# A change to a kernel

A Trainium2 kernel in raw Bass. Each change is traced through the code before it is run; then its result is given, and at the end why.

## The inputs

From the reference program:

~~~python
D_MODEL = 2048
BATCH = 1
SEQ = 256
DEPTH = 1
N_ATT_HEADS = 8
HEAD_DIM = 128
ATT_WIDTH = N_ATT_HEADS * HEAD_DIM
DILATED_PATTERNS = ((128, 1), (512, 4), (2048, 16))
ATT_BLOCK = 128
N_SGU_GROUPS = 8
SGU_WIDTH = 1024
SGU_GROUP_DIM = SGU_WIDTH // N_SGU_GROUPS
SGU_CHUNK = 128
N_BRANCHES = 2
BRANCH_WIDTH = 1024
IN_COLS = 3 * ATT_WIDTH + 2 * SGU_WIDTH + N_BRANCHES * D_MODEL
N_REL_BUCKETS = 32
REL_MAX_DISTANCE = 2048
N_EXPERTS = 16
N_EXPERT_GROUPS = 4
EXPERTS_PER_GROUP = N_EXPERTS // N_EXPERT_GROUPS
TOP_K = 2
D_EXPERT = 1024
DEEPNORM_ALPHA = (2 * DEPTH) ** 0.25
DEEPNORM_BETA = (8 * DEPTH) ** -0.25
LN_EPS = 1e-5
N_MOD = 6
kernel_name = "hybrid_dilated_sgu_grouped_moe_deepnorm"
_drawn_inputs = setup_inputs
def setup_inputs(seed: int = 0) -> dict:
    key = jax.random.key(seed)
    ks = jax.random.split(key, 24)
    nrm = lambda k, shape, s: jax.random.normal(k, shape, jnp.float32) * s
    D, L = D_MODEL, DEPTH
    return {
        'x': nrm(ks[0], (BATCH, SEQ, D), 1.0),
        'c': nrm(ks[1], (BATCH, D), 1.0),
        'rel_bias': nrm(ks[2], (N_REL_BUCKETS, N_ATT_HEADS), 0.5),
        'router_w': nrm(ks[3], (D, N_EXPERTS), D ** -0.5),
        'router_b': nrm(ks[4], (N_EXPERTS,), 0.01),
        'ada_w': nrm(ks[5], (L, D, N_MOD * D), D ** -0.5),
        'ada_b': nrm(ks[6], (L, N_MOD * D), 0.02),
        'w_in': nrm(ks[7], (L, D, IN_COLS), D ** -0.5),
        'sgu_ln_g': 1.0 + nrm(ks[8], (L, SGU_WIDTH), 0.02),
        'sgu_ln_b': nrm(ks[9], (L, SGU_WIDTH), 0.02),
        'sgu_w': nrm(ks[10], (L, N_SGU_GROUPS, SGU_CHUNK, SGU_CHUNK), SGU_CHUNK ** -0.5),
        'sgu_b': 1.0 + nrm(ks[11], (L, N_SGU_GROUPS, SGU_CHUNK), 0.02),
        'w_branch': nrm(ks[12], (L, N_BRANCHES, BRANCH_WIDTH, D), BRANCH_WIDTH ** -0.5),
        'w_out': nrm(ks[13], (L, D, D), DEEPNORM_BETA * D ** -0.5),
        'ln1_g': 1.0 + nrm(ks[14], (L, D), 0.02),
        'ln1_b': nrm(ks[15], (L, D), 0.02),
        'ln2_g': 1.0 + nrm(ks[16], (L, D), 0.02),
        'ln2_b': nrm(ks[17], (L, D), 0.02),
        'exp_w_gate': nrm(ks[18], (L, N_EXPERTS, D, D_EXPERT), D ** -0.5),
        'exp_w_up': nrm(ks[19], (L, N_EXPERTS, D, D_EXPERT), D ** -0.5),
        'exp_w_down': nrm(ks[20], (L, N_EXPERTS, D_EXPERT, D), DEEPNORM_BETA * D_EXPERT ** -0.5),
    }
def setup_inputs(seed=0):
    import zlib
    import numpy as np
    out = dict(_drawn_inputs(seed))
    spreads = {}
    factors = {'router_b': 8.0,
     'sgu_ln_g': 3.626,
     'sgu_ln_b': 8.0,
     'sgu_b': 3.578,
     'ln2_g': 2.903,
     'ln2_b': 2.827}
    for name, (base, spread) in spreads.items():
        noise = np.random.default_rng([zlib.crc32(name.encode()), seed]).standard_normal(out[name].shape)
        drawn = base * np.exp(spread * noise) if base else spread * noise
        out[name] = __import__('jax').numpy.asarray(drawn.astype(out[name].dtype))
    for name, factor in factors.items():
        out[name] = (out[name] * factor).astype(out[name].dtype)
    return out
~~~

## The kernel

This version passes the check below. Parts that the changes do not touch are left out, as marked.

~~~python
from contextlib import ExitStack
import concourse.bass as bass
from concourse import mybir
F32 = mybir.dt.float32
I32 = mybir.dt.int32
ALU = mybir.AluOpType
ACT = mybir.ActivationFunctionType
AX_X = mybir.AxisListType.X
P = 128
D = 2048
T = 256
TT = T // P
# ... lines 13 to 16 left out
NE = 16
# ... lines 18 to 26 left out
SLOT = KC * UW
CAP = 64
EXTRA = {1: (64, 32, 2), 2: (96, 32, 3), 3: (128, 64, 4), 4: (192, 64, 7)}
GRP = 4
# ... lines 31 to 72 left out
for _i, (_kind, _j) in list(enumerate(W_UNITS))[BY_ROWS:]:
    for _m in range(4 if _kind == "branch" else 2):
        for _h in range(2):
            SCHEDULE.append(("part", _i, _m, _h))
# ... lines 77 to 88 left out
def expert_at(g, le):
    return le % GRP * GRP + g + le // GRP
# ... lines 91 to 95 left out
    a = 2 * rounds(x) + 1
    return {"oneT": a, "h0": a + 1, "t0": a + 2, "h1": a + 3, "t1": a + 4, "y0": a + 5, "s0": a + 6, "y1": a + 7,
            "all": a + 8}[event]
def act_count(x, event):
    a = rounds(x) + 1
    return {"oneT": a, "h0": a + 1, "t0": a + 2, "h1": a + 3, "all": a + 4}[event]
def dve_count(x, event):
    a = 2 * rounds(x) + 1
    return {"tokens": a, "h0": a + 1, "h1": a + 2, "y0": a + 3, "s0": a + 4, "y1": a + 5, "all": a + 6}[event]
SUM_BANKS = (6, 7, 2, 3)
# ... lines 106 to 115 stand in the diff
BANK_JOBS = 2 + 2 * GRP
ADD_JOB = (0, 1, 3, 4, 5, 6, 8, 9)
GATHER_JOB = (7, 2)
def add_job(g, of, q, last):
    return g * BANK_JOBS + 1 + ADD_JOB[2 * of + q] - (last and of == GRP - 1)
def gather_job(g, pair):
    return g * BANK_JOBS + 1 + GATHER_JOB[pair] - (0 if pair else BANK_JOBS) if pair or g else 0
def program(nc, x_tok_d, x_T_d, c_T_d, rel_bias_d, router_w_d, router_b_d, ada_w_d, ada_b_d, ada_bT_d, w_in_d,
            sgu_g_d, sgu_b_d, sgu_wT_d, sgu_bias_d, w_branch_d, w_out_d, ln1_g_d, ln1_b_d, ln2_g_d, ln2_b_d,
            w_up_gate_d, w_down_d, square_d, slots_d, buckets_d, out_d):
    with ExitStack() as ctx:
        def sb(name, cols, dt=F32, parts=P):
            return ctx.enter_context(nc.sbuf_tensor(name, [parts, cols], dt))
        def sem(name):
            return ctx.enter_context(nc.semaphore(name))
        ring = sb("ring", RING * SLOT)
        region_a = sb("region_a", KC * T)
# ... lines 133 to 143 left out
        work = sb("work", 1024)
# ... lines 145 to 156 left out
        router_w = region_g[:, 3840:3840 + KC * NE]
        counts = sb("counts", NE, I32)
        psum = [ctx.enter_context(nc.psum_tensor(f"bank{i}", [P, 512], F32)) for i in range(8)]
        def slot(n):
            return ring[:, (n % RING) * SLOT:(n % RING + 1) * SLOT]
        ident = square[:, 0:P]
        upper = square[:, P:2 * P]
        xmT = region_a[:, :].rearrange("p (k t) -> p k t", t=T)
        acc = region_a[:, :].rearrange("p (a d) -> p a d", a=TT)
# ... lines 166 to 179 left out
        gating_bias = work[:, :]
        biased = [work2[:, 0:512], work2[:, 512:1024]]
        ln1g, ln1b = region_e[:, :], region_d[:, :]
        ln2g, ln2b = region_g[:, 0:D], region_g[:, D:2 * D]
        xx = [None] + [t[:, a:a + KC * n].rearrange("p (k s) -> p k s", s=n)
                       for t, a, n in ((region_c, 0, 32), (region_c, 512, 32), (region_c, 1024, 64), (region_d, 0, 64))]
        hot = region_e[:, 0:TT * GRP * CAP].rearrange("p (a e s) -> p a e s", a=TT, e=GRP)
        hotw = region_e[:, 512:768].rearrange("p (a n) -> p a n", a=TT)
        hotx = region_e[:, 768:896].rearrange("p (a s) -> p a s", a=TT)
        hotwx = region_e[:, 896:1152].rearrange("p (a n) -> p a n", a=TT)
        passing = region_e[:, 1152:1664]
        back = [t[:, a:a + T].rearrange("p (a t) -> p a t", a=TT)
                for t, a in [(region_d, 1024 + T * r) for r in range(4)] + [(region_e, 1664)]]
# ... lines 193 to 198 stand in the diff
        tmp = [work[:, 0:512], work[:, 512:1024]]
        prob = [work2[:, 0:384], work2[:, 384:768]]
        ada_rows = sb("ada_rows", 2 * UW)
        back0 = [back[0], ada_rows[:, 0:T].rearrange("p (a t) -> p a t", a=TT)]
        pT = region_g[:, 2048:2048 + 2 * 3 * P]
        pTs = [pT[:, 0:3 * P], pT[:, 3 * P:]]
        ada_row = [ada_rows[:, 0:UW], ada_rows[:, UW:]]
        att_o = small[:, 0:16]
        nmax2 = [att_o[:, 0:2], att_o[:, 2:4]]
        rsum2 = [att_o[:, 4:6], att_o[:, 6:8]]
# ... lines 209 to 213 left out
        lmv = small[:, 208:212].rearrange("p (a s) -> p a s", s=2)
        lrstd = small[:, 212:214]
        router_b = small[:, 216:232]
        lgT = work[0:NE, 0:T]
# ... lines 218 to 248 left out
        first_out = sem("first_chunk_taken_dve")
# ... lines 250 to 256 left out
        s_ln2 = sem("ln2_loaded")
        s_toed = sem("toeplitz_stored")
        s_toe = sem("toeplitz_loaded")
        s_out = sem("out_stored")
# ... lines 261 to 297 left out
        l_var = sem("ln_var_ready")
        l_std = sem("ln_std_ready")
# ... lines 300 to 312 left out
        hotw_ready = sem("hotw_ready")
        t_full = sem("turned_full")
        t_taken = sem("turned_taken")
        m_full = [sem(f"bank{b}_full") for b in SUM_BANKS]
        m_taken = [sem(f"bank{b}_taken") for b in SUM_BANKS]
        h_full = sem("h_full")
        h_silu = sem("h_silu")
        hid_ready = sem("hid_ready")
        y_full = sem("y_full")
        y_ready = sem("y_ready")
# ... lines 323 to 329 stand in the diff
            v_part = region_b[:, :] if odd else slot(n)[:, 0:8 * UW]
            z_part = region_d[:, :] if odd else slot(n)[:, 8 * UW:12 * UW]
            return v_part.rearrange("p (u kn) -> p u kn", u=2), z_part.rearrange("p (u kn) -> p u kn", u=1)
        def half_loaded(eng, n, h):
            if n in ODD_ROWS:
                eng.wait_ge(odd_rows[h], 16 * (ODD_ROWS.index(n) + 1))
            else:
                eng.wait_ge(loaded[n % RING][h], 16 * fills(n))
        def e_half_loaded(eng, g, t, h):
            i, use = place_of(t, h), (2 * t + h) // E_PLACES
# ... lines 340 to 362 left out
        def _(sp):
            def first_condition(c):
                cols = slice(c * KC * P, (c + 1) * KC * P)
                for m in (SC1, SH1):
                    sp.dma_start(slot(AT["ada", ADA_UNITS.index((m, 0))])[:, cols], ada_w_d[m * 4][:, cols])\
                      .then_inc(first_ada[c], 16)
            def first_row(c):
                for dst, kind, width in zip(row_parts(AT["rows", 0]), ("v", "z"), (2, 1)):
                    first, cols = IN_COL[kind] // UW, slice(c * UW, (c + 1) * UW)
                    sp.dma_start(dst[:, :, cols], w_in_d[first:first + width, :, cols].rearrange("u p n -> p u n"))\
                      .then_inc(first_rows[c], 16)
            def x_part(r):
                cols = slice(r * 4 * T, (r + 1) * 4 * T)
                sp.dma_start(region_a[:, cols], x_T_d[:, cols]).then_inc(s_xT[r], 16)
            def store_bias_rows():
                sp.wait_ge(s_toer, 1)
                rows = toe_row.rearrange("h (o j) -> h o j", o=1).to_broadcast([H, P, TOE])
                sp.dma_start(toe_dram[:, :, :], rows).then_inc(s_toed, 16)
            def load_bias():
                sp.wait_ge(s_toed, 16)
                blocks = bass.AP(toe_dram[:, :, :].tensor, P - 1, [[TOE - 1, P], [P * TOE, H], [1, T]])
                sp.dma_start(toep, blocks).then_inc(s_toe, 16)
            def load_gating():
                sp.dma_start(sgu_wT[:, :], sgu_wT_d).then_inc(s_sguw, 16)
                sp.dma_start(sgu_g, sgu_g_d.to_broadcast([P, G * P])).then_inc(s_sgubc, 16)
                sp.dma_start(sgu_b, sgu_b_d.to_broadcast([P, G * P])).then_inc(s_sgubc, 16)
                sp.dma_start(gating_bias, sgu_bias_d.to_broadcast([P, G * P])).then_inc(s_sgubc, 16)
            def load_router():
                sp.dma_start(slots[:, :], slots_d).then_inc(s_router, 16)
                sp.dma_start(router_w[:, :], router_w_d).then_inc(s_router, 16)
                sp.dma_start(router_b, router_b_d.to_broadcast([P, NE])).then_inc(s_router, 16)
            def load_unit_half(n, h):
# ... lines 395 to 405 left out
                sp.dma_start(slot(n)[:, half], src[:, half]).then_inc(loaded[n % RING][h], 16)
            after_unit = {BY_ROWS + 1: store_bias_rows, BY_ROWS + 2: load_gating, BY_ROWS + 3: load_bias,
                          BY_ROWS + 4: load_router}
            sp.dma_start(cT[:, :], c_T_d).then_inc(s_c, 16)
# ... lines 410 to 417 left out
            sp.wait_ge(first_mm, 2)
# ... lines 419 to 421 left out
            sp.wait_ge(ada_mm, 2)
            load_unit_half(RING, 1)
            load_unit_half(RING + 1, 1)
            for n, (kind, i) in list(enumerate(STREAM))[RING + 2:]:
                if kind != "rows":
                    unit_used(sp, n - RING)
                if kind == "rows":
                    for part, (dst, kind, width) in enumerate(zip(row_parts(n), ("v", "z"), (2, 1))):
                        if i >= 2:
                            sp.wait_ge(rows_used, 2 * (i - 2) + part + 1)
                        landed = odd_rows[part] if n in ODD_ROWS else loaded[n % RING][part]
                        first = IN_COL[kind] // UW
                        rows = w_in_d[first:first + width, :, i * 4 * UW:(i + 1) * 4 * UW]
                        sp.dma_start(dst, rows.rearrange("u p kn -> p u kn")).then_inc(landed, 16)
# ... lines 436 to 442 left out
            def load_half(g, t, h):
                e, s = expert_at(g, t // E_UNITS), t % E_UNITS
                part = slice(h * SLOT // 2, (h + 1) * SLOT // 2)
                src = w_up_gate_d[bass.ds(e, 1), s, :, part] if s < 4 else w_down_d[bass.ds(e, 1), s - 4, :, part]
                sp.dma_start(expert_half(t, h), src.rearrange("o p n -> p (o n)")).then_inc(expert_landed(t, h), 16)
            def half_multiplied(g, t, h):
                ne, s = g * GRP + t // E_UNITS, t % E_UNITS
                if (s, h) in ((1, 1), (3, 1)):
                    sp.wait_ge(h_full, ne * 2 + (s + 1) // 2)
                elif h == 1 and s >= 4:
                    sp.wait_ge(y_full, ne * 2 + s - 3)
                else:
                    sp.wait_ge(half_used, ne * HALVES + HALF_NO[s, h] + 1)
                sp.sem_inc(slot_freed, 1)
            for t in range(RING):
                unit_used(sp, NFRONT + t - RING)
                for h in range(2):
                    load_half(0, t, h)
            sp.wait_ge(lg_full, TT)
            load_half(0, RING, 0)
            with sp.Fori(0, NE // GRP - 1) as g:
                for i in range(E_PLACES, TURN_HALVES):
                    half_multiplied(g, (i - E_PLACES) // 2, (i - E_PLACES) % 2)
                    load_half(g, i // 2, i % 2)
                for i in (E_PLACES - 1, *range(E_PLACES - 1)):
                    half_multiplied(g, LAST_USE[i] // 2, LAST_USE[i] % 2)
                    load_half(g, GRP * E_UNITS + i // 2, i % 2)
            for i in range(E_PLACES, TURN_HALVES):
                half_multiplied(NE // GRP - 1, (i - E_PLACES) // 2, (i - E_PLACES) % 2)
                load_half(NE // GRP - 1, i // 2, i % 2)
            half_multiplied(NE // GRP - 1, LAST_USE[E_PLACES - 1] // 2, LAST_USE[E_PLACES - 1] % 2)
            sp.dma_start(ln2g, ln2_g_d.to_broadcast([P, D])).then_inc(s_ln2, 16)
            sp.dma_start(ln2b, ln2_b_d.to_broadcast([P, D])).then_inc(s_ln2, 16)
# ... lines 476 to 482 stand in the diff
        def _(pool):
            pool.memset(eps[:, :], EPS).then_inc(s_ones, 1)
            pool.memset(ones[:, :], 1.0).then_inc(s_ones, 1)
            pool.memset(cond_pad[:, :], 0.0).then_inc(s_pad, 1)
            pool.memset(ada_bias[:, :], 0.0).then_inc(s_biaspad, 1)
            pool.wait_ge(s_sguw, 16)
            w3 = sgu_wT[:, :].rearrange("p (g t) -> p g t", g=G)
            pool.affine_select(out=w3, in_=w3, compare_op=ALU.is_ge, fill=0.0, base=0,
                               pattern=[[0, G], [1, P]], channel_multiplier=-1).then_inc(causal, 1)
        def sum_bank(x, a, c):
# ... lines 493 to 540 left out
        def gather_pair(pe, g, pair):
            pe.wait_ge(hot_ready, g + 1)
            for b in range(len(SUM_BANKS)):
                pe.wait_ge(m_taken[b], gather_job(g, pair) + 1)
                for kk in range(4):
                    k = 4 * b + kk
                    for a in range(TT):
                        last = nc.tensor.matmul(psum[SUM_BANKS[b]][:, kk * P:(kk + 1) * P], x1[:, a, k * P:(k + 1) * P],
# ... lines 549 to 551 left out
        def pair_due(g, le):
            if le == 1:
                return g, 1
            if le == GRP - 1 and g < NE // GRP - 1:
                return g + 1, 0
            return None
        def expert_pe(pe, mm, g, le, xs):
            ne = g * GRP + le
            last_turn = g == NE // GRP - 1
# ... lines 561 to 584 left out
            def turn(src, blocks=2):
                for b in range(blocks):
                    last = nc.tensor.transpose(psum[5][:, b * P:(b + 1) * P], src[:, b * P:(b + 1) * P], ident)
# ... lines 588 to 592 left out
            def add_up(of, q):
                pe.wait_ge(y_ready, (g * GRP + of) * 2 + 3 + q)
                if q == 0:
                    pe.wait_ge(extras_added, g * GRP + of + 1)
                for a in range(TT):
                    for c in range(2):
                        b = 2 * a + c
                        pe.wait_ge(m_taken[b], add_job(g, of, q, last_turn) + 1)
                        scatter(psum[SUM_BANKS[b]][:, :], back0[of % 2], 0, ysb[q], c, a).then_inc(m_full[b], 1)
            def turn_weights():
                pe.wait_ge(hotw_ready, ne + 1)
                pe.wait_ge(t_taken, ne * 3 + 1)
                turn(hotw.rearrange("p a n -> p (a n)")).then_inc(t_full, 1)
                pe.wait_ge(t_taken, ne * 3 + 2)
            def extra(sec):
                def run(x):
# ... lines 609 to 629 left out
                    elif sec == "turn":
                        for q in range(R):
# ... lines 632 to 635 left out
                            for i in range(4):
                                last = nc.tensor.transpose(own[:, i * P:(i + 1) * P], passing[:, i * P:(i + 1) * P],
                                                           ident)
# ... lines 639 to 656 left out
                    elif sec == "turn E":
                        pe.wait_ge(xd, d("h1"))
                        pe.wait_ge(t_taken, ne * 3 + 3)
# ... lines 660 to 683 left out
            if le % 2 == 0 and not xs:
                for b in range(len(SUM_BANKS)):
                    pe.wait_ge(m_taken[b], gather_job(g, le // 2) + 2)
            if xs:
# ... lines 688 to 692 left out
                for b in range(len(SUM_BANKS)):
                    pe.wait_ge(m_taken[b], add_job(g, le, 0, last_turn) + 1)
# ... lines 695 to 702 left out
            if len(xs) == 1:
                extra("gather")(1)
                pe.wait_ge(y_ready, ne * 2 + 1)
# ... lines 706 to 709 left out
            elif len(xs) == 2:
                extra("gather")(1)
                pe.wait_ge(y_ready, ne * 2 + 1)
# ... lines 713 to 720 left out
            elif xs:
                pe.wait_ge(y_ready, ne * 2 + 1)
# ... lines 723 to 727 left out
            else:
                pe.wait_ge(y_ready, ne * 2 + 1)
# ... lines 730 to 743 left out
            pe.wait_ge(y_ready, ne * 2 + 2)
# ... lines 745 to 764 left out
            pe.wait_ge(t_taken, ne * 3 + 3)
# ... lines 766 to 785 left out
            pe.wait_ge(t_taken, ne * 3 + 4)
# ... lines 787 to 795 left out
            if not xs and le == GRP - 1 and not last_turn:
# ... lines 797 to 801 left out
            early = le == GRP - 1 and not xs
# ... lines 803 to 807 left out
            if le == GRP - 1:
# ... lines 809 to 815 left out
        def _(pe):
            def mm(out, lhsT, rhs, start, stop):
                return nc.tensor.matmul(out, lhsT, rhs, start=start, stop=stop)
            def ada_step(a):
# ... lines 820 to 830 left out
                if m in (G1, G2):
                    last = mm(psum[7][:, :], ones[:, :], src, True, True)
                else:
                    for c in range(4):
                        last = mm(psum[7][:, c:c + 1], src[:, c * P:(c + 1) * P], ones[:, 0:1], True, True)
# ... lines 836 to 864 left out
            def first_step(c):
# ... lines 866 to 869 left out
                if c > 0:
                    pe.wait_ge(first_out, c)
                for half in range(2):
                    last = mm(psum[7][:, half:half + 1], ada_row[c % 2][:, half * P:(half + 1) * P], ones[:, 0:1],
# ... lines 874 to 878 left out
            def first_rows_part(c, jobs):
                wv, wz = row_parts(AT["rows", 0])
                for i, m in jobs:
                    w = wz[:, 0, c * UW:(c + 1) * UW] if i == 2 else wv[:, i, c * UW:(c + 1) * UW]
                    last = mm(psum[job_bank(JOB[i, m])][:, :], xmT[:, c, m * P:(m + 1) * P], w, c == 0, False)
# ... lines 884 to 888 left out
            mm(psum[5][0:H, 0:TOE], rel[:, :], buckets, True, True).then_inc(s_toep, 1)
# ... lines 890 to 909 left out
            for r in range(1, 4):
                half_loaded(pe, AT["rows", r], 0)
                wv, wz = row_parts(AT["rows", r])
                for i in range(BY_ROWS):
                    w = (wz[:, 0, :] if i == 2 else wv[:, i, :]).rearrange("p (k n) -> p k n", k=4)
                    for m in range(TT):
# ... lines 916 to 921 left out
                        for kk in range(4):
                            if i == 0 and m == 0:
                                pe.wait_ge(xm_ready, 4 * r + kk + 1)
                            last = mm(psum[job_bank(JOB[i, m])][:, :], xmT[:, 4 * r + kk, m * P:(m + 1) * P],
# ... lines 926 to 932 left out
            def part(i, m, h):
# ... lines 934 to 950 left out
                if kind == "branch":
                    src = attT if h == 0 else uT
                    for k in range(8):
                        last = mm(bank[:, h * T:(h + 1) * T], w[:, 8 * h + k, m * P:(m + 1) * P], src[:, k, :],
                                  k == 0, k == 7)
                elif by_rows:
                    src = mixT if kind == "out" else xmT
                    for k in range(8 * h, 8 * h + 8):
                        last = mm(bank[:, :], src[:, k, m * P:(m + 1) * P], w[:, k, :], k == 0, k == KC - 1)
                else:
                    c = 2 * m + h
                    for k in range(KC):
                        if c == 0 and k == 8:
                            half_loaded(pe, n, 1)
                        last = mm(bank[:, h * T:(h + 1) * T], w[:, k, c * P:(c + 1) * P], xmT[:, k, :],
# ... lines 966 to 968 left out
            def att(s):
                if s < H:
# ... lines 971 to 974 left out
                    mm(psum[4][:, 0:P], qT[:, s, 0:P], kT[:, s, 0:P], True, True)
                    mm(psum[4][:, P:3 * P], qT[:, s, P:T], kT[:, s, :], True, True).then_inc(sc_full, 1)
                if 1 <= s <= H:
# ... lines 978 to 981 left out
                    for b in range(3):
                        last = nc.tensor.transpose(psum[5][:, b * P:(b + 1) * P], pr[:, b * P:(b + 1) * P], ident)
                    last.then_inc(pt_full, 1)
                if s >= 2:
# ... lines 986 to 990 left out
                    mm(psum[6][:, 0:T], v[:, 0, h * P:(h + 1) * P], ptb[:, 0:T], True, False)
                    mm(psum[6][:, P:T], v[:, 1, h * P:(h + 1) * P], ptb[:, T:3 * P], False, True).then_inc(o_full, 1)
            def mix(m):
# ... lines 994 to 1003 left out
                for q in range(4):
                    grp = 4 * (m % 2) + q
                    out = bank[:, q * P:(q + 1) * P]
                    last = mm(out, zv[:, a, grp * P:(grp + 1) * P], sgu_wT[:, grp * P:(grp + 1) * P], True, True)
                last.then_inc(mix_full, 1)
            def turn_x1(a, m):
# ... lines 1010 to 1012 left out
                for kk in range(4):
                    k = 4 * m + kk
                    last = nc.tensor.transpose(psum[4 + m][:, kk * P:(kk + 1) * P], x1[:, a, k * P:(k + 1) * P], ident)
                last.then_inc(xt_full, 1)
            def logits(a, m):
# ... lines 1018 to 1021 left out
                for k in range(4 * m, 4 * m + 4):
                    last = mm(psum[a][0:NE, 0:P], router_w[:, k * NE:(k + 1) * NE], hmT[:, k, a * P:(a + 1) * P],
# ... lines 1024 to 1026 left out
            for step in SCHEDULE:
                if step == ("part", NW - 1, 1, 1):
                    for m in range(3):
                        turn_x1(0, m)
                if step[0] == "part":
                    part(*step[1:])
# ... lines 1033 to 1049 left out
            for a in range(TT):
                last = nc.tensor.transpose(psum[4][:, a * NE:(a + 1) * NE], lgT[:, a * P:(a + 1) * P], ident[0:NE, 0:NE])
            last.then_inc(lg_turned, 1)
            pe.wait_ge(mask_ready, 1)
            mm(psum[5][:, 0:NE], upper, mask[:, 0:NE], True, True)
            mm(psum[5][:, NE:2 * NE], ones[:, :], mask[:, 0:NE], True, False)
            mm(psum[5][:, NE:2 * NE], upper, mask[:, NE:2 * NE], False, True)
            mm(psum[5][:, 2 * NE:3 * NE], ones[:, :], mask[:, 0:NE], True, False)
            mm(psum[5][:, 2 * NE:3 * NE], ones[:, :], mask[:, NE:2 * NE], False, True).then_inc(place_full, 1)
            pe.wait_ge(routed, 1)
            kinds = [mybir.EngineType.PE]
            pe.addr_align(bass.FETCH_BLOCK_INSTRUCTIONS, offset=LOOP_SLOT, max_nops=0)
            nc.br("pe_experts", engines=kinds)
            with nc.body("pe_experts", valid_engines=kinds):
                asked = []
                large_announced[0] = pe.mark_branch_hint_location()
                gather_pair(pe, 0, 0)
                for g in range(NE // GRP):
                    for le in range(GRP):
                        e = expert_at(g, le)
                        count = pe.value_load(counts[0:1, e:e + 1], min_val=0, max_val=T)
                        here = few_tokens(pe, f"pe{g}_{le}", count, lambda xs: expert_pe(pe, mm, g, le, xs),
                                          large_announced.get(g) if le == 0 else None)
# ... lines 1073 to 1078 stand in the diff
        def take_pair(act, g, pair):
            for b in range(len(SUM_BANKS)):
                act.wait_ge(m_full[b], gather_job(g, pair) + 1)
                for kk in range(4):
                    k = 4 * b + kk
                    ins = act.activation(xe[:, k, pair * P:(pair + 1) * P], psum[SUM_BANKS[b]][:, kk * P:(kk + 1) * P],
                                         ACT.Identity, scale=modcol[:, 2 * KC + k:2 * KC + k + 1],
                                         bias=modcol[:, 3 * KC + k:3 * KC + k + 1])
                ins.then_inc(m_taken[b], 1)
        def expert_act(act, g, le, xs):
            ne = g * GRP + le
            def take_turned(x, j):
                C = strips(x)
                out = hidT[x][:, 4 * j:4 * j + 4, :].rearrange("p (c a) s -> p a c s", c=C)
                return act.activation(out, psum[5][:, 0:4 // C * P].rearrange("p (a c s) -> p a c s", a=4 // C, c=C),
                                      ACT.Copy)
            def extra(sec):
                def run(x):
# ... lines 1097 to 1102 left out
                    if sec == "A":
                        for q in range(rounds(x)):
                            act.wait_ge(xp, ne * pe_count(x, "all") + 2 * q + 1)
                            act.activation(passing, own[:, :], ACT.Copy).then_inc(xa, 1)
                        act.wait_ge(xp, p("oneT"))
                        act.activation(back[x].rearrange("p a t -> p (a t)"), psum[5][:, 0:2 * P], ACT.Copy)\
# ... lines 1109 to 1123 left out
            def take_weights():
                act.wait_ge(t_full, ne * 3 + 1)
                act.activation(back0[le % 2].rearrange("p a t -> p (a t)"), psum[5][:, 0:2 * P], ACT.Copy)\
                   .then_inc(t_taken, 1)
# ... lines 1128 to 1132 left out
            for j, (one, two) in enumerate((("B", "C"), ("D", "E"))):
# ... lines 1134 to 1140 left out
                take_turned(0, j).then_inc(t_taken, 1)
# ... lines 1142 to 1147 left out
        def _(act):
# ... lines 1149 to 1162 left out
            for c in range(4):
# ... lines 1164 to 1169 left out
                ins = act.activation(ada_row[c % 2][:, 0:2 * P], psum[6][:, 0:2 * P], ACT.Copy)
# ... lines 1171 to 1174 left out
                if c == 0:
                    act.wait_ge(s_toep, 1)
                    act.activation(toe_row, psum[5][0:H, 0:TOE], ACT.Copy).then_inc(s_toer, 1)
            for a in range(2, ADA_FIRST):
# ... lines 1179 to 1182 left out
                act.activation(ada_row[a % 2], psum[6][:, :], ACT.Copy).then_inc(ada_acc, 1)
            def evict(i, m):
# ... lines 1185 to 1190 left out
                if kind == "q":
                    ins = act.activation(qT[:, chunk:chunk + 2, :], pair, ACT.Copy)
                elif kind == "k":
                    ins = act.activation(kT[:, chunk:chunk + 2, :], pair, ACT.Copy)
                elif kind == "v":
                    ins = act.activation(v[:, m, j * UW:(j + 1) * UW], src, ACT.Copy)
# ... lines 1197 to 1208 left out
            def ada_take(a):
                m, j = ADA_UNITS[a]
                act.wait_ge(ada_sum, a + 1)
                if m == G1:
                    ins = act.activation(g1b[:, j * UW:(j + 1) * UW], psum[7][:, :], ACT.Copy)
                elif m == G2:
                    c, q = j % 2, j // 2
                    half = slice(64 * c, 64 * c + 64)
                    act.activation(g2x[half, q * UW:(q + 1) * UW], psum[7][half, :], ACT.Copy)
                    for i in range(2):
                        strip = slice(64 * c + 32 * i, 64 * c + 32 * i + 32)
                        ins = act.activation(g2n[strip, q * 256:(q + 1) * 256], psum[7][strip, i * 256:(i + 1) * 256],
                                             ACT.Copy)
                else:
                    col = (2 if m == SC2 else 3) * KC + 4 * j
                    ins = act.activation(modcol[:, col:col + 4], psum[7][:, 0:4], ACT.Copy)
                ins.then_inc(ada_outa, 1)
            def att(s):
# ... lines 1227 to 1233 left out
                if s >= 2:
                    act.wait_ge(o_full, s - 1)
                    act.activation(attT[:, s - 2, :], psum[6][:, 0:T], ACT.Copy).then_inc(o_taken, 1)
# ... lines 1237 to 1239 left out
            for step in SCHEDULE:
                if step[0] == "part" and step[3] == 1 and not by_dve(JOB[step[1], step[2]]):
# ... lines 1242 to 1257 left out
            def root(first, a):
                act.wait_ge(l_var, first + a + 1)
                act.activation(lrstd[:, a:a + 1], lmv[:, a, 1:2], ACT.Sqrt, bias=eps[:, :]).then_inc(l_std, 1)
# ... lines 1261 to 1268 left out
            def copy_logits(a):
                act.wait_ge(lg_full, a + 1)
                act.activation(lgT[:, a * P:(a + 1) * P], psum[a][0:NE, 0:P], ACT.Copy).then_inc(lg_copied, 1)
# ... lines 1272 to 1281 left out
            act.activation(aff, aff, ACT.Exp).then_inc(lg_exp, 1)
            for a in range(TT):
                act.activation(acc[:, a, :], x1[:, a, :], ACT.Copy, scale=ALPHA).then_inc(acc_ready, 1)
            act.wait_ge(routed, 1)
            take_pair(act, 0, 0)
            asked = []
            for g in range(NE // GRP):
                for le in range(GRP):
                    e = expert_at(g, le)
                    count = act.value_load(counts[0:1, e:e + 1], min_val=0, max_val=T)
                    here = few_tokens(act, f"act{g}_{le}", count, lambda xs: expert_act(act, g, le, xs))
# ... lines 1293 to 1298 stand in the diff
        @block.vector
        def _(dve):
            links = [0]
            def link(ins):
                links[0] += 1
                ins.then_inc(link_dve, 1)
                dve.wait_ge(link_dve, links[0])
            link(dve.memset(rel[BUCKETS:BUCKETS + 1, :], 1.0))
            dve.sem_inc(s_relone, 1)
            dve.wait_ge(s_cond, 1)
            def scaled(x, gamma, beta, a, first, done):
                def columns(t, q):
                    return t[..., q * 512:(q + 1) * 512]
                def centred(q):
                    part = columns(x[:, a, :], q)
                    return dve.scalar_tensor_tensor(out=part, in0=part, scalar=lmv[:, a, 0:1], in1=columns(gamma, q),
                                                    op0=ALU.subtract, op1=ALU.mult)
                dve.wait_ge(l_var, first + a + 1)
                centred(0)
                dve.wait_ge(l_std, first + a + 1)
                link(dve.reciprocal(lrstd[:, a:a + 1], lrstd[:, a:a + 1]))
                for q in range(4):
                    part = columns(x[:, a, :], q)
                    dve.scalar_tensor_tensor(out=part, in0=part, scalar=lrstd[:, a:a + 1], in1=columns(beta, q),
                                             op0=ALU.mult, op1=ALU.add).then_inc(done, 1)
                    if q < 3:
                        link(centred(q + 1))
            def ada_take(a):
# ... lines 1327 to 1333 left out
                if m == SH1:
                    dve.wait_ge(ada_out, a + 1)
                    dve.wait_ge(s_xT[j], 16)
                    for k in range(4 * j, 4 * j + 4):
                        dve.tensor_scalar(xmT[:, k, :], xmT[:, k, :], modcol[:, k:k + 1],
                                          modcol[:, KC + k:KC + k + 1], ALU.mult, ALU.add).then_inc(xm_ready, 1)
            def ada_part(a, ks):
# ... lines 1341 to 1347 left out
                if gain and ks[0] == 0:
                    dve.wait_ge(s_bias, 16)
                    link(dve.tensor_scalar(dst, ada_bias[:, :], ident[:, 4 * m + j:4 * m + j + 1], None, ALU.mult))
                w = slot(AT["ada", a]).rearrange("p (k n) -> p k n", n=UW)
                for k in ks:
                    if k == 8:
                        half_loaded(dve, AT["ada", a], 1)
                    if k == 0 and not gain:
                        ins = dve.tensor_scalar(dst, w[:, 0, :], condT[:, 0:1], None, ALU.mult)
                    else:
                        ins = dve.scalar_tensor_tensor(out=dst, in0=w[:, k, :], scalar=condT[:, k:k + 1], in1=dst,
                                                       op0=ALU.mult, op1=ALU.add)
                    if k < KC - 1:
                        link(ins)
# ... lines 1362 to 1366 left out
            for c in range(4):
# ... lines 1368 to 1375 left out
                if c < 3:
                    ins.then_inc(first_out, 1)
                    dve.wait_ge(first_out, c + 1)
# ... lines 1379 to 1382 left out
                dve.tensor_scalar(xmT[:, c, :], xmT[:, c, :], modcol[:, c:c + 1], modcol[:, KC + c:KC + c + 1],
                                  ALU.mult, ALU.add).then_inc(xm_ready, 1)
# ... lines 1385 to 1391 left out
            def att(s):
                if s < H:
# ... lines 1394 to 1399 left out
                    dve.scalar_tensor_tensor(out=pr[:, 0:P], in0=psum[4][:, 0:P], scalar=QSCALE,
                                             in1=toep[:, s, P:T], op0=ALU.mult, op1=ALU.add)
                    ins = dve.scalar_tensor_tensor(out=pr[:, P:3 * P], in0=psum[4][:, P:3 * P], scalar=QSCALE,
                                                   in1=toep[:, s, :], op0=ALU.mult, op1=ALU.add)
# ... lines 1404 to 1413 left out
                if s < H:
                    dve.wait_ge(s_exp, s + 1)
                    link(dve.reciprocal(rinv, rsum2[s % 2]))
                    dve.tensor_scalar(pr[:, 0:P], pr[:, 0:P], rinv[:, 0:1], None, ALU.mult)
                    ins = dve.tensor_scalar(pr[:, P:3 * P], pr[:, P:3 * P], rinv[:, 1:2], None, ALU.mult)
                    ins.then_inc(p_norm, 1)
            def gating_norm():
# ... lines 1421 to 1425 left out
                link(ins)
# ... lines 1427 to 1430 left out
                link(dve.reciprocal(zrstd, zrstd))
                for a in range(TT):
                    for q in range(G):
                        n = a * G + q
                        z = zv[:, a, q * P:(q + 1) * P]
                        ins = dve.tensor_scalar(z, z, zmv[:, n, 0:1], zrstd[:, n:n + 1], ALU.subtract, ALU.mult)
                link(ins)
                for a in range(TT):
                    ins = dve.tensor_tensor(zv[:, a, :], zv[:, a, :], sgu_g, ALU.mult)
                link(ins)
# ... lines 1441 to 1443 left out
            def gated(m):
# ... lines 1445 to 1448 left out
                link(dve.tensor_tensor(mixed, psum[4 + m % 3][:, :], gating_bias[:, half * 512:(half + 1) * 512],
                                       ALU.add))
                dve.tensor_tensor(u, u, mixed.rearrange("p (q t) -> p q t", q=4), ALU.mult).then_inc(mix_taken, 1)
            def evict(i, m):
# ... lines 1453 to 1457 left out
                if kind == "branch":
                    dve.wait_ge(act_emptied, evictions(JOB[i - 1, m // 2]))
                    ins = dve.tensor_tensor(t, bank, gates[:, m, :, :].rearrange("p b t -> p (b t)"), ALU.mult)
# ... lines 1461 to 1463 left out
                else:
# ... lines 1465 to 1467 left out
                    dve.tensor_tensor(t, bank, g1b[:, cols], ALU.mult).then_inc(dve_emptied, 1)
                    dve.wait_ge(dve_emptied, evictions(job))
                    link(dve.scalar_tensor_tensor(out=x1[:, m, cols], in0=x1[:, m, cols], scalar=ALPHA, in1=t,
                                                  op0=ALU.mult, op1=ALU.add))
                    ins = dve.bn_stats(lstat[:, m, j, :], x1[:, m, cols])
                    if j == 3:
                        link(ins)
                        if m == 0:
                            dve.wait_ge(s_ln1, 32)
                        dve.bn_aggr(lmv[:, m, :], lstat[:, m, :, :].rearrange("p n s -> p (n s)")).then_inc(l_var, 1)
                        scaled(x1, ln1g, ln1b, m, 0, x1_ready)
            for step in SCHEDULE:
                if step[0] == "part" and step[3] == 1 and by_dve(JOB[step[1], step[2]]):
# ... lines 1481 to 1489 left out
                elif step == ("ada", len(ADA_UNITS) - 1):
# ... lines 1491 to 1496 left out
                    link(dve.memset(gcmp, 0.0))
# ... lines 1498 to 1500 left out
            for kk in range(4):
                k = KC - 4 + kk
                ins = dve.tensor_scalar(hmT[:, k, P:T], psum[7][:, kk * P:(kk + 1) * P],
                                        modcol[:, 2 * KC + k:2 * KC + k + 1],
                                        modcol[:, 3 * KC + k:3 * KC + k + 1], ALU.mult, ALU.add)
# ... lines 1506 to 1508 left out
            lg = psum[4][:, 0:2 * NE]
            link(dve.tensor_tensor(tiles(aff, NE), tiles(lg, NE),
                                   router_b.rearrange("p (a e) -> p a e", a=1).to_broadcast([P, TT, NE]), ALU.add))
            link(dve.tensor_reduce(gsc[:, 0:TT], tiles(aff, NE), AX_X, ALU.max))
            for a in range(TT):
                ins = dve.tensor_scalar(aff[:, a * NE:(a + 1) * NE], aff[:, a * NE:(a + 1) * NE], gsc[:, a:a + 1],
                                        None, ALU.subtract)
            ins.then_inc(lg_sub, 1)
            dve.wait_ge(lg_exp, 1)
            link(dve.tensor_reduce(gsc[:, 0:TT], tiles(aff, NE), AX_X, ALU.add))
            link(dve.reciprocal(gsc[:, 2:2 + TT], gsc[:, 0:TT]))
            for a in range(TT):
                ins = dve.tensor_scalar(aff[:, a * NE:(a + 1) * NE], aff[:, a * NE:(a + 1) * NE],
                                        gsc[:, 2 + a:3 + a], None, ALU.mult)
            link(ins)
            def ranks(out, val, buf, n):
# ... lines 1525 to 1533 left out
                link(ins)
                link(dve.tensor_reduce(out.rearrange("p (n j) -> p n j", j=4), c.rearrange("p n i j -> p n j i"),
                                       AX_X, ALU.add))
            ranks(rank, aff, cmp_, TT * NG)
            link(dve.tensor_scalar(sel, rank, 1.5, None, ALU.is_lt))
            link(dve.tensor_tensor(best, sel, aff, ALU.mult))
            link(dve.tensor_reduce(gsc, best.rearrange("p (n j) -> p n j", j=4), AX_X, ALU.add))
            ranks(grank, gsc, gcmp, TT)
            link(dve.tensor_scalar(grank, grank, 0.5, None, ALU.is_lt))
            in_best = grank.rearrange("p (n o) -> p n o", o=1).to_broadcast([P, TT * NG, 4])
            dve.tensor_tensor(mask.rearrange("p (n j) -> p n j", j=4), sel.rearrange("p (n j) -> p n j", j=4),
                              in_best, ALU.mult).then_inc(mask_ready, 1)
            link(dve.tensor_tensor(best.rearrange("p (n j) -> p n j", j=4), best.rearrange("p (n j) -> p n j", j=4),
                                   in_best, ALU.mult))
            link(dve.tensor_reduce(gsc[:, 0:TT], tiles(best, NE), AX_X, ALU.add))
            link(dve.reciprocal(gsc[:, 2:2 + TT], gsc[:, 0:TT]))
            for a in range(TT):
                ins = dve.tensor_scalar(wts[:, a * NE:(a + 1) * NE], best[:, a * NE:(a + 1) * NE],
                                        gsc[:, 2 + a:3 + a], None, ALU.mult)
            link(ins)
            dve.wait_ge(place_full, 1)
            link(dve.scalar_tensor_tensor(out=place, in0=psum[5][:, 0:2 * NE], scalar=-FAR, in1=mask,
                                          op0=ALU.add, op1=ALU.mult))
            link(dve.tensor_scalar(place, place, FAR, None, ALU.add))
            dve.tensor_copy(counts[:, :], psum[5][:, 2 * NE:3 * NE]).then_inc(routed, 1)
            dve.wait_ge(routed, 1)
            dve.wait_ge(acc_ready, TT)
            dve.sem_inc(y_ready, 2)
            for b in range(len(SUM_BANKS)):
                dve.sem_inc(m_taken[b], 1)
            dve.sem_inc(t_taken, 1)
# ... lines 1565 to 1570 left out
            def mark_tokens(g, first):
                for le in range(GRP):
# ... lines 1573 to 1576 left out
            def turn_of_experts(g, more):
                def expert_dve(ne, e, le, xs):
                    def extra(sec):
                        def run(x):
# ... lines 1581 to 1588 left out
                            if sec == "A":
                                for a in range(TT):
                                    dve.tensor_scalar(hotx[:, a, 0:n], slots[:, first:first + n], chosen(e, a), None,
                                                      ALU.is_equal)
                                    ins = dve.tensor_scalar(hotwx[:, a, :].rearrange("p (c s) -> p c s", s=n),
                                                            slot_no(first, n, C), chosen(e, a), weight(e, a),
                                                            ALU.is_equal, ALU.mult)
                                ins.then_inc(xd, 1)
                                for q in range(R):
# ... lines 1598 to 1604 left out
                                    dve.tensor_tensor(dst, own[:, :].rearrange("p (i c s) -> p i c s", i=4, c=C),
                                                      col(2), ALU.mult).then_inc(xd, 1)
# ... lines 1607 to 1611 left out
                            elif sec in "BD":
# ... lines 1613 to 1615 left out
                                dve.tensor_tensor(hidx[x], hidx[x], own[:, m:2 * m], ALU.mult).then_inc(xd, 1)
                                dve.wait_ge(xd, d(event))
                            else:
# ... lines 1619 to 1622 left out
                                dve.tensor_tensor(passing[:, 0:m], own[:, 0:m], gate, ALU.mult).then_inc(xd, 1)
                                dve.wait_ge(xp, p("all" if q else "s0"))
                                dst = acc[:, :, q * 1024:(q + 1) * 1024].rearrange("p a (c n) -> p a c n", c=C)
# ... lines 1626 to 1640 left out
                    def add(bank, q, a, c):
                        dst = acc[:, a, q * 1024 + c * 512:q * 1024 + (c + 1) * 512]
                        return dve.tensor_tensor(dst, bank[:, :], dst, ALU.add)
                    def scale(q):
                        dve.wait_ge(y_full, ne * 2 + 1 + q)
                        dve.tensor_tensor(ysb[q], psum[q][:, :], g2x[:, q * UW:(q + 1) * UW], ALU.mult)\
                           .then_inc(y_ready, 1)
                    def add_up(of, q):
                        for b in range(len(SUM_BANKS)):
                            dve.wait_ge(m_taken[b], add_job(g, of, q, not more) + 1)
                        for a in range(TT):
                            for c in range(2):
                                b = 2 * a + c
                                dve.wait_ge(m_full[b], add_job(g, of, q, not more) + 1)
                                add(psum[SUM_BANKS[b]], q, a, c).then_inc(m_taken[b], 1)
# ... lines 1656 to 1659 left out
                    for j, (one, two) in enumerate((("B", "C"), ("D", "E"))):
# ... lines 1661 to 1664 left out
                        dve.tensor_tensor(hid[j], silu_g[j], psum[j][:, 256:512], ALU.mult).then_inc(hid_ready, 1)
# ... lines 1666 to 1670 left out
                    early = le == GRP - 1 and not xs
# ... lines 1672 to 1674 left out
                    if le == GRP - 1:
# ... lines 1676 to 1678 left out
                        for b in range(len(SUM_BANKS)):
                            dve.wait_ge(m_taken[b], add_job(g, le, 1, not more) + 2)
# ... lines 1681 to 1684 left out
                for le in range(GRP):
                    count = dve.value_load(counts[0:1, bass.ds(expert_at(g, le), 1)], min_val=0, max_val=T)
                    ne, e = g * GRP + le, expert_at(g, le)
                    if more and le == GRP // 2:
                        mark_tokens(g, GRP)
                    for a in range(TT):
                        ins = dve.tensor_scalar(hotw[:, a, :].rearrange("p (c s) -> p c s", s=CAP),
                                                slot_no(0, CAP, 2), chosen(e, a), weight(e, a),
                                                ALU.is_equal, ALU.mult)
# ... lines 1694 to 1697 left out
                    for le, (ne, e, count, here) in enumerate(asked):
                        more_tokens(dve, f"dve{le}{where}", mybir.EngineType.DVE, count, here,
                                    lambda xs: expert_dve(ne, e, le, xs))
                return rest
            mark_tokens(0, 0)
            with nc.Fori(0, NE // GRP - 1, engines=[mybir.EngineType.DVE], hint_back_edge=True) as g:
                rest = turn_of_experts(g, True)
            rest_last = turn_of_experts(NE // GRP - 1, False)
            dve.wait_ge(s_ln2, 32)
            for a in range(TT):
                for q in range(4):
# ... lines 1709 to 1716 stand in the diff
def kernel(**inputs):
    import numpy as np
    import concourse.bacc as bacc
    from concourse.bass_utils import run_bass_kernel_spmd
    a = {k: np.asarray(v) for k, v in inputs.items()}
    square = np.zeros((P, 2 * P), np.float32)
    square[:, :P] = np.eye(P)
    square[:, P:] = np.triu(np.ones((P, P)), 1)
    slots = np.broadcast_to(np.arange(T, dtype=np.float32), (P, T))
    buckets = np.zeros((BUCKETS + 1, TOE), np.float32)
# ... lines 1727 to 1742 left out
    gate_up = gate_up.reshape(NE, 2, 2, 8, P, 2, UW).transpose(0, 5, 2, 4, 3, 1, 6).reshape(NE, 4, P, SLOT)
    down = a["exp_w_down"][0].reshape(NE, 8, P, 2, 1024).transpose(0, 3, 2, 1, 4).reshape(NE, 2, P, SLOT)
    arrays = {
# ... lines 1746 to 1749 left out
        "router_w": a["router_w"].reshape(KC, P, NE).transpose(1, 0, 2).reshape(P, KC * NE),
# ... lines 1751 to 1773 left out
~~~

## The check

Each version is built for the chip and then run in the instruction-level simulator with its race detector on. The run must end, and the outputs must be finite and agree with the reference within bounds. A version can fail by a data race, a semaphore race, a deadlock, NaN or inf, wrong values, a read of memory that it has not written, or a refusal by the build. The simulator fills memory that was never written with NaN and refuses most reads of bytes that still belong to an earlier tile.

## Change 1, to the kernel above

~~~diff
--- before.py
+++ after.py
@@ -106,10 +106,11 @@
 HALF_NO = {sh: n for n, sh in enumerate(((0, 0), (0, 1), (1, 0), (2, 0), (2, 1), (3, 0), (4, 0), (5, 0)))}
 HALVES = len(HALF_NO)
 E_PLACES = 7
-LOOP_SLOT = 104
+LOOP_SLOT = 84
 TURN_HALVES = 2 * GRP * E_UNITS
 def place_of(t, h):
     return (2 * t + h) % TURN_HALVES % E_PLACES
+NORM_BANKS = (0, 1, 4, 5)
 LAST_USE = [max(range(i, TURN_HALVES, E_PLACES)) for i in range(E_PLACES)]
 def uses(i):
     return len(range(i, TURN_HALVES, E_PLACES))
@@ -193,6 +194,7 @@
         hidT = [region_f[:, a:a + 8 * n].rearrange("p (k s) -> p k s", s=n)
                 for a, n in ((0, 64), (512, 32), (768, 32), (1024, 64), (1536, 64))]
         ysb = [sgu_wT[:, 0:512], sgu_wT[:, 512:1024]]
+        row_scale = work[:, 0:P]
         silu_g = [work[:, 0:256], work[:, 256:512]]
         hid = [work2[:, 0:256], work2[:, 256:512]]
         hidx = [None, work[:, 512:640], work[:, 640:768], work[:, 768:1024], work2[:, 512:768]]
@@ -323,7 +325,11 @@
         x_pe = [None] + [sem(f"extra{x}_pe") for x in EXTRA]
         x_act = [None] + [sem(f"extra{x}_act") for x in EXTRA]
         x_dve = [None] + [sem(f"extra{x}_dve") for x in EXTRA]
-        out_ready = sem("out_ready")
+        out_ready = sem("second_tile_ready")
+        first_out = sem("first_tile_ready")
+        centred_ready = sem("centred_part_ready")
+        scale_ready = sem("diagonal_scale_ready")
+        normed_full = sem("normed_part_full")
         block = ctx.enter_context(nc.Block())
         def row_parts(n):
             odd = n in ODD_ROWS
@@ -476,7 +482,7 @@
             for a in range(TT):
                 for q in range(4):
                     cols = slice(q * 512, (q + 1) * 512)
-                    sp.wait_ge(out_ready, 4 * a + q + 1)
+                    sp.wait_ge(out_ready if a else first_out, q + 1)
                     sp.dma_start(out_d[a * P:(a + 1) * P, cols], acc[:, a, cols]).then_inc(s_out, 16)
             sp.wait_ge(s_out, 16 * 4 * TT)
         @block.gpsimd
@@ -1073,6 +1079,18 @@
                         asked.append((g, le, count, here))
                 nc.br("pe_experts_end", engines=kinds)
             nc.switch_bb("pe_experts_end")
+            pe.wait_ge(s_ln2, 32)
+            pe.wait_ge(y_ready, 2 * NE + 2)
+            pe.wait_ge(t_taken, 3 * NE + 1)
+            for q in range(4):
+                mm(psum[NORM_BANKS[q]][:, :], ident, ln2b[:, q * 512:(q + 1) * 512], True, False)
+            for b in range(len(SUM_BANKS)):
+                pe.wait_ge(m_taken[b], add_job(NE // GRP - 1, GRP - 1, 1, True) + 2)
+            pe.wait_ge(scale_ready, 1)
+            for q in range(4):
+                pe.wait_ge(centred_ready, q + 1)
+                mm(psum[NORM_BANKS[q]][:, :], row_scale, acc[:, 0, q * 512:(q + 1) * 512], False, True)\
+                  .then_inc(normed_full, 1)
             for g, le, count, here in asked:
                 more_tokens(pe, f"pe{g}_{le}", mybir.EngineType.PE, count, here,
                             lambda xs: expert_pe(pe, mm, g, le, xs))
@@ -1293,6 +1311,10 @@
                     asked.append((g, le, count, here))
             for a in range(TT):
                 root(TT, a)
+            for q in range(4):
+                act.wait_ge(normed_full, q + 1)
+                act.activation(acc[:, 0, q * 512:(q + 1) * 512], psum[NORM_BANKS[q]][:, :], ACT.Copy)\
+                   .then_inc(first_out, 1)
             for g, le, count, here in asked:
                 more_tokens(act, f"act{g}_{le}", mybir.EngineType.Activation, count, here,
                             lambda xs: expert_act(act, g, le, xs))
@@ -1709,8 +1731,17 @@
                     ins = dve.bn_stats(lstat[:, a, q, :], acc[:, a, q * 512:(q + 1) * 512])
                 link(ins)
                 dve.bn_aggr(lmv[:, a, :], lstat[:, a, :, :].rearrange("p n s -> p (n s)")).then_inc(l_var, 1)
-            for a in range(TT):
-                scaled(acc, ln2g, ln2b, a, TT, out_ready)
+                if a == 0:
+                    dve.wait_ge(l_var, TT + 1)
+                    for q in range(4):
+                        part = acc[:, 0, q * 512:(q + 1) * 512]
+                        dve.scalar_tensor_tensor(out=part, in0=part, scalar=lmv[:, 0, 0:1],
+                                                 in1=ln2g[:, q * 512:(q + 1) * 512], op0=ALU.subtract, op1=ALU.mult)\
+                           .then_inc(centred_ready, 1)
+                    dve.wait_ge(l_std, TT + 1)
+                    link(dve.reciprocal(lrstd[:, 0:1], lrstd[:, 0:1]))
+                    dve.tensor_scalar(row_scale, ident, lrstd[:, 0:1], None, ALU.mult).then_inc(scale_ready, 1)
+            scaled(acc, ln2g, ln2b, 1, TT, out_ready)
             rest()
             rest_last()
 _OUT = (1, T, D)
~~~

### Trace

1. The hunks, in the diff's order.
 - `LOOP_SLOT` goes from 104 to 84, and `NORM_BANKS = (0, 1, 4, 5)` is new.
 - `row_scale = work[:, 0:P]` is a new view over bytes that `silu_g[0]`, `tmp[0]`, `lgT` and `gating_bias` also use.
 - `out_ready` is renamed inside `sem(...)`. New names are `first_out`, `centred_ready`, `scale_ready` and `normed_full`.
 - SP waits on `out_ready if a else first_out`, value `q + 1`, before each store of `acc`.
 - PE gains four identity matmuls of `ln2b` into banks 0, 1, 4, 5, then four of `row_scale` by `acc[:, 0, ...]`.
 - ACT gains four copies from those banks back into `acc[:, 0, ...]`, each incrementing `first_out`.
 - DVE centres tile 0, builds `row_scale`, and calls `scaled` for tile 1 only.

2. `LOOP_SLOT = 84` feeds `pe.addr_align(bass.FETCH_BLOCK_INSTRUCTIONS, offset=LOOP_SLOT, max_nops=0)`. The printed PE additions all follow the loop. How the builder treats the offset is not printed, and the Trainium skill does not say. It alters instruction placement, not data, so no verdict rests on it.

3. Bank occupancy before the bias matmuls. Banks 0 and 1 are read by `scale`, which increments `y_ready`. The start adds 2 and each of 16 experts adds 2, so `2 * NE + 2` = 34 is reached only when the last `scale(1)` has completed. The `hid` reads of banks 0 and 1 precede that through `hid_ready` and the down product. Bank 5's transposes from `turn` are released by `t_taken`: 1 at the start plus 3 per expert gives 49 = `3 * NE + 1`. Bank 4's expert uses stand in left-out lines; the printed uses of it before the change (attention, `gated`, `turn_x1` and `lg` among them) precede the expert loop.

4. Accumulation. The first matmul in each bank has start True and the second has start False, stop True. One group is open per bank and the four banks differ, so no `first_mm` clears another group's bits. Bank contents become `ln2b + diag(rstd) * centred`, and `ident` as lhsT copies every row. Operands are SBUF F32, output 512 columns, one bank exactly. Legal.

5. `row_scale` against older users of `work`. `silu_g[0]` is read by DVE in the `hid_ready` multiply, and DVE writes `row_scale` after the expert loop. ACT's write of it feeds that multiply. PE waits `scale_ready` ≥ 1 before reading. The out-of-line extra paths come back before the tail as before. `lmv[:, 0, 0:1]` is guarded by `l_var` ≥ `TT + 1` = 3, and `lrstd` by `l_std` ≥ 3. These agree with `root(TT, a)`, whose `l_var` wait is 3 then 4.

6. Tile 0's chain on three engines. DVE centres part q, incrementing `centred_ready`; PE waits `q + 1` and issues `normed_full`; ACT waits `normed_full` ≥ `q + 1` and writes `acc[:, 0, ...]`. In that chain each write to `acc` follows PE's read of the same part. PE has no circular wait: `ln2b` comes from SP through `s_ln2` ≥ 32, and SP issues those loads before its stores. Sound up to the store.

7. The store: is `first_out` a fresh count? Earlier, in the same function `program`, there stands `first_out = sem("first_chunk_taken_dve")`. The diff then writes `first_out = sem("first_tile_ready")`, also at `program` level and before `block = ctx.enter_context(nc.Block())`. The engine bodies and helpers such as `first_step` are closures defined after that line, so every use of the name resolves to the second semaphore. The old one is created and never used.

8. The other users of the name, then. On DVE, in `for c in range(4):`, there is `if c < 3: ins.then_inc(first_out, 1)` followed by `dve.wait_ge(first_out, c + 1)`: c = 0, 1, 2 bring the count to 1, 2, 3. On PE, `if c > 0: pe.wait_ge(first_out, c)` waits 1, 2, 3. This early protocol still works on the rebound semaphore, so nothing stalls there. No printed line clears the count, so it stays 3 through the expert phase.

9. The tail by hand. SP has issued the `ln2g` and `ln2b` loads.
 - a = 0, q = 0: wait `first_out` ≥ 1, count 3, passes at once.
 - q = 1: wait 2, passes. q = 2: wait 3, passes.
 - q = 3: wait 4, met by ACT's first copy, which finished only part 0.
 - a = 1: `out_ready` ≥ 1 to 4, each incremented by `scaled` for tile 1, four increments. Correct.

10. Does any other SP wait hold the q = 0 store back? The last waits before it are `half_multiplied(...)`, on `h_full`, `y_full` or `half_used`, all PE progress in the last group. They say PE has finished reading a weight half. After that come DVE's last `add_up` writes into `acc`, its centring `out=part`, and ACT's `act.activation(acc[:, 0, ...])`. The unprinted lines directly before the hunk's loop cannot be claimed; the hunk context goes straight from the `ln2b` load to the loop, with line 476 beginning at `for a in range(TT)`. So nothing orders the DMA read of `acc[:, 0, 0:512]` with those writes.

11. Race kind. DVE's three increments are ordered far ahead of ACT's four, through the whole kernel, so each wait value is met by one fixed increment. The semaphore counts are deterministic; the unordered pair is a memory pair: SP's DMA read of `acc` against writes by DVE and ACT. The values stored would also be unnormalised, but a detector meets the unordered access first.

12. Weighing. The riskier-looking matmul normalisation closes by its waits, apart from bank 4's unprinted history. The name reuse is certain on every schedule: three of four stores of tile 0 are released by increments from the start of the kernel, and the fourth by the copy of part 0. The forecast is a data race on `acc[:, 0, ...]`, with wrong output as its consequence.

Verdict before the run: it fails with a data race (chance of passing: 3 in 100).

### Result

The version failed with a data race.

~~~text
RaceCondition: Single-core race (core 0)
READ(region_a) without proper synchronization with prior op WRITE(region_a) which is DVE instruction #896, but this READ is only synchronized with DVE instructions through #895. The current op is SDMA packets on HWDGE queue of SP (qSPDynamicHW) engines 0,1,2,3,4,5,6,7,8,9,10,11,12,13,14,15 (#319 on engine 0).
Prior Instruction I-43060 : DVE TensorTensor wait:S[bank6_full]>=37 out=[dt.float32@region_a_set:[[4096, 128], [1, 512]]] in=[dt.float32@bank6_set:[[512, 128], [1, 512]], dt.float32@region_a_set:[[4096, 128], [1, 512]]] op=AluOpType.add  update:S[bank6_taken]++1
Current Instruction I-824 :  SP DMACopy wait:S[first_tile_ready]>=1 out=[dt.float32@out_set:[[2048, 128], [1, 512]]] in=[dt.float32@region_a_set:[[4096, 128], [1, 512]]] queue=qSPDynamicHW mode=Copy oob_is_err=True cce_op=AluOpType.bypass single_packet=False ant_dge_precooked=True  update:S[out_stored]+=16
~~~

## Trying a fix

Steps 7 to 9 found it. `S[first_tile_ready]>=1` is the first tile-0 store, passed by the early increments. DVE #896's wait of 37 is `add_job(3, 2, 0, True) + 1`, still adding into tile 0. The repair gives the tail its own Python name.

~~~diff
--- before.py
+++ after.py
@@ -327,5 +327,5 @@
         x_dve = [None] + [sem(f"extra{x}_dve") for x in EXTRA]
         out_ready = sem("second_tile_ready")
-        first_out = sem("first_tile_ready")
+        first_tile_out = sem("first_tile_ready")
         centred_ready = sem("centred_part_ready")
         scale_ready = sem("diagonal_scale_ready")
@@ -483,5 +483,5 @@
                 for q in range(4):
                     cols = slice(q * 512, (q + 1) * 512)
-                    sp.wait_ge(out_ready if a else first_out, q + 1)
+                    sp.wait_ge(out_ready if a else first_tile_out, q + 1)
                     sp.dma_start(out_d[a * P:(a + 1) * P, cols], acc[:, a, cols]).then_inc(s_out, 16)
             sp.wait_ge(s_out, 16 * 4 * TT)
@@ -1315,5 +1315,5 @@
                 act.wait_ge(normed_full, q + 1)
                 act.activation(acc[:, 0, q * 512:(q + 1) * 512], psum[NORM_BANKS[q]][:, :], ACT.Copy)\
-                   .then_inc(first_out, 1)
+                   .then_inc(first_tile_out, 1)
             for g, le, count, here in asked:
                 more_tokens(act, f"act{g}_{le}", mybir.EngineType.Activation, count, here,
~~~

The early protocol returns to its own semaphore, so `first_tile_ready` counts only ACT's four copies, and each tile-0 store waits for its own part through DVE, PE and ACT. No instruction or semaphore is added, so placement and totals stay. What remains is what the race hid: bank 4's unprinted uses. PE's wait on `extras_added` in the last `add_up` likely orders those before the bias matmuls, so a pass is expected. Chance of passing: 91 in 100.

The patched version passed the check.

The run confirms that with `first_tile_out` the race is gone and no second fault shows in the simulator; the patched version was not run on a chip. The patch cures the fault and gives up no part of the change. The forecast's words on `extras_added` and bank 4 rest on left-out lines, so the pass supports the bank's reuse in the check but does not prove that reason. No other printed place needs the same mend.

## Why change 1 failed

The rule is Python's: a name in a closure takes the binding in force when the body runs, and both bindings stand in `program` before the engine bodies. Before the change SP waited on `out_ready`, which `scaled` alone incremented, after the sums were final. A chip could be harmed too: the redirected waits for 1, 2 and 3 are met early in the kernel, so nothing holds those three stores until the sums are final, and the fourth passes at ACT's copy of part 0 (not run).

The trace in hindsight. Steps 7 to 10 hold and decided it: the rebinding, the count left by the early protocol, and the absence of any other printed SP wait on DVE's or ACT's writes to `acc`. The add named in the message belongs to the third expert of the last group, earlier than the last `add_up` that step 10 cites, but of the same kind.

Step 1 is wrong to list `first_out` among the new names: `program` already bound it, as step 7 finds. Step 6 says that each write to `acc` follows PE's read of the same part; that is true of ACT's copy only, since DVE's centring write comes before PE's read and is ordered by `centred_ready`. Step 10 speaks of unprinted lines directly before the store loop; there are none, because the `ln2b` load is line 475 and the loop begins at line 476. Its conclusion is unchanged.

Step 2 left `LOOP_SLOT` = 84 open, and step 3 left bank 4's expert uses to left-out lines. The patched version keeps both and passes, which settles them for the check only. The recounts hold: `y_ready` 2 + 32 = 34, `t_taken` 1 + 48 = 49, `l_var` 3 then 4.

To carry over. When a change adds a semaphore under a new Python name, search the whole enclosing function for that name: a second binding before the engine bodies redirects every earlier increment and wait to the new semaphore, so recount its value at the new wait.
